# A change to a kernel

A Trainium2 kernel in raw Bass. Each change is traced through the code before it is run; then its result is given, and at the end why.

## The inputs

From the reference program:

~~~python
D_MODEL = 1024
BATCH = 1
SEQ = 1024
DEPTH = 1
N_HEADS = 8
HEAD_DIM = 64
ATT_WIDTH = N_HEADS * HEAD_DIM
PATTERNS = ((128, 1), (512, 4), (2048, 16))
SSM_GROUPS = 16
SSM_GROUP_CH = 16
SSM_WIDTH = SSM_GROUPS * SSM_GROUP_CH
SSM_STATE = 64
D_FF = 2048
CONV_W = 3
IN_WIDTH = 3 * ATT_WIDTH + SSM_WIDTH + 2 * D_MODEL
EPS = 1e-6
NEG_INF = -1e30
CHUNK = 128
A_GROUPS = 8
A_WIDTH = 512
A_HEAD = A_WIDTH // A_GROUPS
B_WIDTH = 512
CONV_WIDTH = 3
C_WIDTH = 512
POOL_WINDOWS = (2, 4, 8, 16)
C_GROUP = C_WIDTH // len(POOL_WINDOWS)
IN_TOTAL = 3 * A_WIDTH + 4 * B_WIDTH + 2 * C_WIDTH + 3 * D_MODEL
RMS_EPS = 1e-6
LN_EPS = 1e-5
_first_inputs = second_inputs
_narrow_inputs = second_inputs
_drawn_inputs = setup_inputs
def setup_inputs(seed=0):
    out = dict(first_inputs(seed))
    for name, value in second_inputs(seed + 1).items():
        if name != "x":
            out[name + "_2"] = value
    return out
def setup_inputs(seed=0):
    import zlib
    import numpy as np
    out = dict(_drawn_inputs(seed))
    spreads = {}
    factors = {'g_mix': 8.0,
     'b_gate': 8.0,
     'a_re': 64.0,
     'a_im': 46.8,
     'log_dt': 55.544,
     'b_re': 64.0,
     'b_im': 57.88,
     'c_re': 64.0,
     'c_im': 58.752,
     'b_glu': 8.0,
     'g_ffn': 5.034,
     'b_conv': 7.328}
    for name, (base, spread) in spreads.items():
        noise = np.random.default_rng([zlib.crc32(name.encode()), seed]).standard_normal(out[name].shape)
        drawn = base * np.exp(spread * noise) if base else spread * noise
        out[name] = __import__('jax').numpy.asarray(drawn.astype(out[name].dtype))
    for name, factor in factors.items():
        out[name] = (out[name] * factor).astype(out[name].dtype)
    return out
~~~

## The kernel

This version passes the check below. Parts that the changes do not touch are left out, as marked.

~~~python
from contextlib import ExitStack, contextmanager
import numpy as np
import concourse.bass as bass
from concourse import mybir
ACT = mybir.ActivationFunctionType
ALU = mybir.AluOpType
F32 = mybir.dt.float32
F32R = mybir.dt.float32r
P = 128
T = 1024
D = 1024
KD = D // P
HALF = 512
NB = 256
HEADS, HD = 8, 64
# ... lines 16 to 21 left out
CHUNK = 8
NCH = T // CHUNK
LOGC = 3
FF = 2048
CONV = 3
W2 = 512
K2 = W2 // P
# ... lines 29 to 33 left out
MASKED = -1e30
N_US, N_QKV, N_GATE, N_PROJ, N_OUT, N_FFN = 0, 1, 7, 15, 19, 23
N_V2, N_S, N_P, N_WO, N_END = 55, 57, 85, 97, 101
# ... lines 37 to 42 stand in the diff
UNITS = ([(kind, 0, p) for p in range(1, 8) for kind in ("fa", "fv")]
         + [("gate", g, j) for g in range(2) for j in range(4)]
         + [("xc", 0, 0), ("zc", 0, 0), ("gate", 2, 0), ("xc", 0, 1), ("gate", 2, 1), ("zc", 0, 1), ("gate", 2, 2)]
# ... lines 46 to 49 left out
UNIT_OF = {u: n for n, u in enumerate(UNITS)}
# ... lines 51 to 59 left out
PREP_STEPS = 24
S5_DVE = dict(zeros_ready=1, krylov_ready=2, ct_ready=4, read_out_ready=5, bu_read=6, x_ready=8, y_read=9, y_gated=11, y_low=13)
S5_ACT = dict(dt_ready=1, turn_ready=3, drive_ready=4, taps_ready=6, yc_ready=7, y_active=9, sig_ready=11, y_high=13)
def unit_of(i):
    return N_F + i if i < NF else N_S + i - NF
def blocks_before(n):
    return min(max(n - N_F, 0), NF) + min(max(n - N_S, 0), NS - NF)
def units_before(n):
# ... lines 68 to 74 stand in the diff
    return sum(KIND[i] == "gate" for i in range(n % 2, n + 1, 2))
ROWS_A = dict(b_ada=48, g_mix=8, b_gate=16, g_ffn=8, b_conv=16, c=8, a_re=8, a_im=8, d_skip=2, b_glu=2,
# ... lines 77 to 79 left out
    at, out = 0, {}
# ... lines 81 to 84 left out
AHEAD = 3
# ... lines 86 to 122 left out
def build(nc, a, out):
    ctx = ExitStack()
    with ctx:
        base = -(-nc.sbuf_base // 512) * 512
        kib = 1024
        def at(name, shape, offset, dt=F32):
            return nc.alloc_sbuf_tensor_at(name, shape, dt, offset=base + offset)
        fence = ctx.enter_context(nc.sbuf_tensor("fence", [P, (nc.sbuf_top - base) // 4], F32))
        act_h = at("act_h", [P, KD, T], 0, F32R)
        act_l = at("act_l", [P, KD, T], 32 * kib, F32R)
        w_h = at("w_h", [P, 2, KD, NB], 64 * kib, F32R)
        w_l = at("w_l", [P, 2, KD, NB], 80 * kib, F32R)
        in2_h = at("in2_h", [P, 4, T], 96 * kib, F32R)
        in2_l = at("in2_l", [P, 4, T], 112 * kib, F32R)
        raw = at("raw", [P, 2, KD, NB], 128 * kib)
# ... lines 138 to 148 left out
        mod = keep("mod", [P, 48])
# ... lines 150 to 153 left out
        late = spot[0]
# ... lines 155 to 181 left out
        h_t = at("h_t", [P, KD, T], 160 * kib)
# ... lines 183 to 241 left out
        two, three = 159 * kib, 191 * kib
        assert spot[0] <= two, spot[0] / kib
        vg = at("vg", [P, QB, W2], three)
        merged = at("merged", [P, KD, T], two)
        w7_h = at("w7_h", [P, NPRE, KD // 2, P], 64 * kib, F32R)
        w7_l = at("w7_l", [P, NPRE, KD // 2, P], 80 * kib, F32R)
        sums_s = at("sum1", [P, KD // 2, P], 78 * kib), at("sum2", [P, KD // 2, P], 94 * kib)
        sums_f = at("sum1_f", [P, KD // 2, P], late), at("sum2_f", [P, KD // 2, P], late + 2 * kib)
        tsum = [at("tb12", [P, KD // 2, 4, HALF], 96 * kib, F32R), at("tb34", [P, KD // 2, 4, HALF], two, F32R)]
        tsum_f = [at("tb12_f", [P, KD // 2, 4, HALF], 96 * kib), at("tb34_f", [P, KD // 2, 4, HALF], two)]
        quads = at("quads", [P, 2, KD, T], 0)
# ... lines 253 to 258 stand in the diff
        o_sq = at("o_sq", [P, LAST_C * P], 96 * kib)
        o_ssq = at("o_ssq", [P, 5, QB], 104 * kib)
        tiles = [(h, qb) for h in range(HEADS) for qb in range(QB - 1, -1, -1)]
        NT = len(tiles)
        NH = QB
        STAGED = 5
# ... lines 265 to 278 left out
        ps = ctx.enter_context(nc.psum_tensor("ps", [P, 4, T], F32))
# ... lines 280 to 285 left out
        f_d = nc.dram_tensor("f_scratch", [2, 2 * KD, P, T], F32).ap()
# ... lines 287 to 306 left out
        def pair(name, n=2):
            return [ctx.enter_context(nc.semaphore(f"{name}{i}")) for i in range(n)]
        ada_in, w_in_, ws_in = pair("ada_in"), pair("w_in"), pair("ws_in")
# ... lines 310 to 312 left out
        x_in, dt_in = pair("x_in", QB // 2), ctx.enter_context(nc.semaphore("dt_in"))
        ada0_in, x2_out = pair("ada0_in", len(ADA_PARTS)), pair("x2_out")
        c_in = ctx.enter_context(nc.semaphore("c_in"))
        f_out, h2_out = (s["s5_in"], 16 * 7), (s["s5_store"], 16 * (3 + 2 * CHUNK))
        f_in = (s["u_in"], 16 * CHUNK), (s["s5_load"], 16 * (CHUNK + 2))
        h2_back = (s["y_in"], 16 + 64), (s["y_spill"], 64), (s["vec_in"], 32)
        hs_in, sg_in, op_in, g2_out, sig_in = x_in[0:3], x_in[3], ada0_in[4], ada0_in[0:2], ada0_in[2:4]
# ... lines 320 to 322 left out
        def later(count):
            return 32 + count
        def beyond(sem, count):
# ... lines 326 to 333 stand in the diff
        def col_a(name, j=0, n=1):
            return cols_a[:, at_a[name] + j:at_a[name] + j + n]
        def col_b(name, j=0, n=1):
            return cols_b[:, at_b[name] + j:at_b[name] + j + n]
        def weights(name, col, n=NB, row=0, k=KD):
            w = a[name][0]
            return w[row:row + k * P, :].rearrange("(k p) n -> p k n", p=P)[:, :, col]
        def raw_of(n):
            return raw[:, 0 if N_GATE + 1 < n < N_PROJ + 2 else n % 2]
        def slot(i):
            return ps[:, i, :]
# ... lines 345 to 348 left out
        def bank_of(n, name):
            i = 4 * (n % 2) + "abed".index(name)
# ... lines 351 to 356 stand in the diff
            return h_streams[b][:]
        def first_of(c):
            return tsum_f[0][:, c // 2, 2 * (c % 2), :]
        def second_of(c):
            return tsum_f[0][:, c // 2, 2 * (c % 2) + 1, :]
        def quarter_of(i):
            return i // 2, slice(HALF * (i % 2), HALF * (i % 2) + HALF)
# ... lines 364 to 399 left out
        def _(sp):
# ... lines 401 to 410 left out
            def first(k, col):
                sp.dma_start(raw[:, k, :, :], weights("w_in", bass.ds(col, NB))).then_inc(w_in_[k], 16)
            def first_chunks(lo, hi, done):
                sp.dma_start(raw[:, 0, lo:hi, :],
                             weights("w_in", bass.ds(3 * ATT, NB), row=lo * P, k=hi - lo)).then_inc(done, 16)
# ... lines 416 to 422 left out
            sp.dma_start(h_d[KD - 2:KD].rearrange("c p t -> p c t"), h_t[:, KD - 2:KD, :]).then_inc(h_top_out[0], 16)
            first(1, 0)
            for m, name in enumerate(("b_re", "b_im")):
                sp.dma_start(b_in[:, m], a[name][0].rearrange("(t g) n c -> (g n) t c", g=2)).then_inc(s["s5_in"], 16)
            for m, name in enumerate(("c_re", "c_im")):
# ... lines 428 to 430 left out
            sp.dma_start(w_glu[:], a["w_glu"][0].rearrange("(k p) n -> p k n", p=P)).then_inc(s["s5_in"], 16)
            sp.dma_start(h_d[0:KD - 2].rearrange("c p t -> p c t"), h_t[:, 0:KD - 2, :]).then_inc(s["h_out"], 16)
# ... lines 433 to 439 stand in the diff
                else:
                    sp.wait_ge(s["w_split"], splits_before(n - 1))
                sp.sem_inc(s["passed"], 1)
                sp.dma_start(raw_of(n)[:, 0:kc, :],
                             weights(name, bass.ds(col, NB), row=row, k=kc)).then_inc(w_in_[k], 16)
# ... lines 445 to 489 left out
            def head(h):
                e, row = h % 2, slice(HD * (h % 2), HD * (h % 2) + HD)
# ... lines 492 to 608 left out
            def load_down(j):
                n, q = N_D + j, j // 4
                load(n, n % 2, "w_down", j % 4 * NB, row=q * W2, kc=K2)
# ... lines 612 to 616 left out
            def f_back(q, hl, dst, tok=slice(0, T)):
                sp.dma_start(dst.bitcast(F32), f_d[hl, 4 * q:4 * q + 4, :, tok].rearrange("c p t -> p c t"))\
                  .then_inc(f_in[q % 2][0], 16)
            for j in range(4):
                load_up(j)
            for n in range(NF):
# ... lines 623 to 626 left out
                if n == NF - 1:
                    sp.wait_ge(*beyond(f_out, 32 * (KD - 1)))
                    for th in range(2):
                        sp.wait_ge(s["prod_done"], NPRE * n + 1 + th)
# ... lines 631 to 633 left out
                elif KIND[n] == "fa":
                    f_store(UNITS[n][2] - 1)
            sp.wait_ge(s["prod_done"], NPRE * (NF - 1) + 5)
            sp.wait_ge(*beyond(h2_out, 32))
            def h_back2(i, c):
                sp.dma_start(h_t[:, c, :], h2_d[c].rearrange("c p t -> p c t")).then_inc(h2_back[i][0], 16)
            for i in range(2):
                h_back2(i, slice(2 * i, 2 * i + 2))
            load_down(2)
# ... lines 643 to 650 stand in the diff
                load_down(j)
# ... lines 652 to 664 stand in the diff
            for h in range(2):
                for c in range(K2):
# ... lines 667 to 788 left out
        def _(pool):
# ... lines 790 to 818 left out
                pool_step = Steps(pool, s["staged"])
# ... lines 820 to 853 left out
            stage_step = Steps(pool, s["staged"])
# ... lines 855 to 891 left out
            def unit_weights(i):
                n = unit_of(i)
                w = raw[:, n % 2]
                w11, w12, w21, w22 = (w[:, k:KD:2, P * h:P * h + P] for h in range(2) for k in range(2))
                sum1, sum2 = sums_f if i < NF else sums_s
                pool.wait_ge(w_in_[n % 2], 16 * (n // 2 + 1))
                if i:
                    pool.wait_ge(s["w7_done"], NPRE * i)
                    pool.wait_ge(s["sum_done"], 4 * i)
                if i == NF:
                    pool.wait_ge(s["gemm"], units_before(N_V2) + 3)
                nc.gpsimd.tensor_tensor(sum1[:], w21, w22, ALU.add).then_inc(s["sum_done"], 1)
                pool.wait_ge(s["sum_done"], 4 * i + 1)
                nc.gpsimd.tensor_tensor(sum2[:], sum1[:], w11, ALU.subtract).then_inc(s["sum_done"], 1)
                nc.gpsimd.tensor_tensor(w21, w11, w21, ALU.subtract).then_inc(s["sum_done"], 1)
                pool.wait_ge(s["sum_done"], 4 * i + 3)
                for o, x in enumerate((sum2[:], w11, sum1[:], w22, w21, w12, w12)):
                    if o == 6:
                        pool.wait_ge(s["w7_done"], NPRE * i + 6)
                        nc.gpsimd.tensor_tensor(w12, w12, sum2[:], ALU.subtract).then_inc(s["sum_done"], 1)
                        pool.wait_ge(s["sum_done"], 4 * i + 4)
                    pool.wait_ge(s["w7_high"], NPRE * i + o + 1)
                    nc.gpsimd.tensor_tensor(w7_l[:, SLOTS[o]], x, w7_h[:, SLOTS[o]].bitcast(F32), ALU.subtract)\
                      .then_inc(s["w7_done"], 1)
            def single_behind(n, m, i, kc):
                pool.wait_ge(s["prod_done"], NPRE * (i - 1) + (5 if m else 2))
# ... lines 918 to 926 stand in the diff
                late_half_first(n)
            for i in range(NF, NS):
# ... lines 929 to 952 left out
        def _(pe):
# ... lines 954 to 970 left out
            def product_pair(slots, k, kc, high, low, ready, base=0, split=None, head=None, within={}):
                for c in range(kc):
# ... lines 973 to 985 left out
                    for i in range(4):
# ... lines 987 to 992 left out
                        for p, (w, x) in enumerate(((w_h, high), (w_h, low), (w_l, high))):
                            last = nc.tensor.matmul(slot(slots[cg])[:, tok], w[:, k, c, P * cg:P * cg + P], x[:, c, tok],
                                                    start=(c == 0 and p == 0), stop=(c == kc - 1 and p == 2),
                                                    skip_group_check=True)
                        if c == kc - 1 and i % 2:
                            last.then_inc(s["gemm"], 1)
            def rows_chunk(dst, k, t0, t, c):
                tok = slice((t0 + t) * P, (t0 + t + 1) * P)
                for p, (w, x) in enumerate(((w_h, act_h), (w_h, act_l), (w_l, act_h))):
                    last = nc.tensor.matmul(dst[:, NB * t:NB * t + NB], x[:, c, tok], w[:, k, c, :],
                                            start=(c == 0 and p == 0), stop=(c == KD - 1 and p == 2),
                                            skip_group_check=True)
# ... lines 1005 to 1010 left out
            def split_done(n):
                pe.wait_ge(s["w_split"], splits_before(n) + 1)
# ... lines 1013 to 1224 left out
            def values(u):
# ... lines 1226 to 1240 left out
                for j in range(2):
                    first, second = 4 * u + 2 * j, 4 * u + 2 * j + 1
# ... lines 1243 to 1294 left out
            for cg in range(2):
                product(slot(2 + cg), 0, cg, KD, act_h, act_l).then_inc(s["gemm"], 1)
            for th in range(2):
                for u in range(4):
                    if th == 0:
                        split_done(N_OUT + 2 + u // 2)
# ... lines 1301 to 1306 left out
                    product_half(slot(u), 1 - u // 2, u % 2, KD, act_h, act_l, th, after=after)\
                        .then_inc(s["gemm"] if th else s["first_half"], 1)
            def seventh(n, o, bank, high, low, first, ready=None):
# ... lines 1310 to 1316 stand in the diff
                                                skip_group_check=True)
                last.then_inc(s["prod_done"], 1)
            def quarter_tokens(x, odd, th):
                return lambda c: x[:, 2 * c + odd, HALF * th:HALF * th + HALF]
            def sums(i, hl):
                return lambda c: tsum[i // 2][:, c, 2 * (i % 2) + hl, :]
# ... lines 1323 to 1328 left out
            def unit(n, early=0):
                fresh = n in (0, NF)
# ... lines 1331 to 1390 left out
            product_half(slot(0), 1, 0, KD, act_h, act_l, 1, each=s["u_ready"], base=U_FFN + KD).then_inc(s["gemm"], 1)
            product_half(slot(1), 1, 1, KD, act_h, act_l, 1).then_inc(s["gemm"], 1)
            product_half(slot(2), 0, 0, KD, act_h, act_l, 1).then_inc(s["gemm"], 1)
            product(slot(3), 0, 1, KD, act_h, act_l).then_inc(s["gemm"], 1)
            for n in range(NF):
                unit(n)
            def down_half(dst, q, cg, k, th, rest=None, after={}):
                tok = slice(HALF * th, HALF * th + HALF)
                for c in range(K2):
                    if rest is not None and c == K2 // 2:
                        split_done(rest)
                    high, low = down_operand(q, c, tok)
                    for p, (w, x) in enumerate(((w_h, high), (w_h, low), (w_l, high))):
                        last = nc.tensor.matmul(dst[:, tok], w[:, k, c, P * cg:P * cg + P], x,
                                                start=(c == 0 and p == 0), stop=(c == K2 - 1 and p == 2))
# ... lines 1406 to 1418 stand in the diff
                    else:
                        pe.wait_ge(s["down_read"], AHEAD + 8 * q + u - 3)
# ... lines 1421 to 1426 stand in the diff
                for u in range(4, KD):
                    n = N_D + 12 + u // 2
                    after = {}
                    if th == 0:
                        if u == 4:
                            pe.wait_ge(s["down_read"], AHEAD + 8 * 3 + 1)
# ... lines 1433 to 1442 left out
            def rows_of(h, b, t):
                bank = V2_BANKS[h][t]
                return ps[:, bank // 2, HALF * (bank % 2) + NB * b:HALF * (bank % 2) + NB * b + NB]
            def rows_tile(h, b, t, c):
                tok = slice((4 * h + t) * P, (4 * h + t + 1) * P)
                for p, (w, x) in enumerate(((w_h, act_h), (w_h, act_l), (w_l, act_h))):
                    last = nc.tensor.matmul(rows_of(h, b, t), x[:, c, tok], w[:, 1 - b, c, :],
                                            start=(c == 0 and p == 0), stop=(c == KD - 1 and p == 2),
                                            skip_group_check=True)
# ... lines 1452 to 1494 left out
            def branch_product(m, cg):
                dst = slot(2 * (m % 2) + cg)
                for th in range(2):
                    for c in range(K2):
                        high, low = operand(m // 4, c, th)
# ... lines 1500 to 1565 left out
        def _(act):
# ... lines 1567 to 1771 left out
            def weights_high(i, o):
                n = unit_of(i)
                w = raw[:, n % 2]
                w11, w12, w21, w22 = (w[:, k:KD:2, P * h:P * h + P] for h in range(2) for k in range(2))
                sum1, sum2 = sums_f if i < NF else sums_s
                src, need = ((sum2[:], 2), (w11, 0), (sum1[:], 2), (w22, 0), (w21, 3), (w12, 0), (w12, 4))[o]
                act.wait_ge(w_in_[n % 2], 16 * (n // 2 + 1))
                if need:
                    act.wait_ge(s["sum_done"], 4 * i + need)
                if i == 0:
                    act.wait_ge(s["gemm"], units_before(N_FFN) + (2 if o < 3 else 4))
                elif i == NF:
                    act.wait_ge(s["gemm"], units_before(N_V2) + (3 if o < 3 else 4))
                else:
                    act.wait_ge(s["prod_done"], NPRE * (i - 1) + o + 1)
                A.activation(w7_h[:, SLOTS[o]], src, ACT.Copy).then_inc(s["w7_high"], 1)
            def part(n, i, func, sem, dst=None):
                if i == 0:
                    act.wait_ge(s["prod_done"], NPRE * n + 6)
                    act.wait_ge(s["r_done"], n + 1)
                    A.activation(dst if dst is not None else quad(n, 0), bank_of(n, "a"), func).then_inc(s["c11_act"], 1)
                    act.wait_ge(s["c11_act"], n + 1 - units_of(TIMES_FIRST, n))
                    return
                act.wait_ge(s["c_done"], 3 * n + {3: 1, 2: 2, 1: 3}[i])
# ... lines 1796 to 1802 stand in the diff
                if o == 0:
                    act.wait_ge(s["prod_done"], NPRE * n + 2)
                    if n not in (0, 1, NF, NF + 1):
                        act.wait_ge(*released(n - 2))
                    A.activation(quad(n, 0), bank_of(n, "a"), ACT.Copy).then_inc(s["p_copied"], 1)
                else:
                    act.wait_ge(s["prod_done"], NPRE * n + 3)
                    A.activation(quad(n, 3), bank_of(n, "e"), ACT.Copy).then_inc(s["p_copied"], 1)
            def conv_first(p, cg):
                c = 2 * p + cg
                if p:
                    act.wait_ge(*beyond(f_out, 32 * p))
# ... lines 1815 to 1840 left out
            for n in range(NF):
# ... lines 1842 to 1879 left out
                if kind == "fa":
                    act.wait_ge(*row_free(n))
                    part(n, 0, ACT.Copy, None, r3[:, 0, 0:HALF])
# ... lines 1883 to 1887 left out
                    f_high(p, 1)
                if more:
# ... lines 1890 to 1895 stand in the diff
                A.activation(slot(c % 4)[:, tok] if c else acc[:], h_t[:, c, tok], ACT.Square).then_inc(s["sq_ready"], 1)
            def h_out2(half):
                act.wait_ge(s["down_read"], AHEAD + 24 + (12 if half else 4))
                act.dma_start(x2_d[4 * half:4 * half + 4].rearrange("c p t -> p c t"), h_t[:, 4 * half:4 * half + 4, :])\
                   .then_inc(x2_out[half], 16)
            def root2(th, src):
                act.wait_ge(s["sums_ready"], 3 + th)
                A.activation(stat[:, 0, 4 * th:4 * th + 4], src, ACT.Sqrt, scale=1.0 / D, bias=eps_sq[:])\
# ... lines 1904 to 1913 left out
            norm_high(U_IN2, slice(0, HALF), lambda c: norm_buf[c % 2], None,
                      {1: lambda: square2(5, 1), 3: lambda: square2(6, 1), 5: lambda: square2(7, 1)},
                      place=first_of)
# ... lines 1917 to 1945 left out
            for n in range(NF, NS):
# ... lines 1947 to 1969 left out
                def place(i):
# ... lines 1971 to 2004 left out
        def _(dve):
# ... lines 2006 to 2218 left out
                v.tensor_copy(prob_t_of(t)[:, 0:HALF], slot(2)[:, 0:HALF]).then_inc(s["ptc0"], 1)
# ... lines 2220 to 2329 left out
            def add_square(c, th=None):
# ... lines 2331 to 2334 left out
                src = sq[:, c % 2, tok] if c < 4 else slot(c % 4)[:, tok]
# ... lines 2336 to 2360 left out
            sum_step = Steps(dve, s["t_sum"])
            def token_sums(phase, b):
                first, x11, x12, x21, x22 = tsum_f[1], *(tsum_f[0][:, b, i, :] for i in range(4))
                t3, t4 = first[:, b, 1, :], first[:, b, 3, :]
                if phase:
                    dve.wait_ge(x2_out[b // 2], 16)
                else:
                    dve.wait_ge(*beyond(h2_out, 32))
                sum_step(v.tensor_tensor(t3, x22, x12, ALU.subtract))
                sum_step(v.tensor_tensor(x12, x12, x11, ALU.subtract))
# ... lines 2371 to 2377 stand in the diff
                if n not in (0, 1, NF, NF + 1):
                    dve.wait_ge(*released(n - 2))
                dve.wait_ge(s["prod_done"], NPRE * n + 2)
                dve.wait_ge(s["p_copied"], 2 * n + 1)
                v.tensor_tensor(quad(n, 1), bank_of(n, "b"), quad(n, 0), ALU.add).then_inc(s["q_done"], 1)
            def out_of(n, i):
                if KIND[n] in ROWS_FIRST:
                    cg, tok = quarter_of(i)
                    return r3[:, cg, tok]
                return quad(n, i)
            def middle(n):
                dve.wait_ge(s["prod_done"], NPRE * n + 5)
# ... lines 2390 to 2397 left out
            def last_sum(n):
                dve.wait_ge(s["prod_done"], NPRE * n + 7)
# ... lines 2400 to 2415 left out
            def conv_rest(p, cg):
                dve.wait_ge(s["acc_ready"], 2 * p + 2 - cg)
                a, row = r3[:, cg, :], r3[:, 2 + cg, :]
                for j in range(1, CONV):
                    ins = v.scalar_tensor_tensor(row[:, j:T], a[:, 0:T - j], col_b("w_conv", j * (FF // P) + 2 * p + cg), row[:, j:T],
# ... lines 2421 to 2466 left out
                if kind == "fv":
                    multiplied(n, 2, 1, last=True)
# ... lines 2469 to 2475 stand in the diff
                        dve.wait_ge(*beyond(h2_back[u // 2], 16))
                    if u == 0:
                        dve.wait_ge(s["down_read"], AHEAD + 8 * q)
                    v.scalar_tensor_tensor(h_t[:, u, :], slot(u % 4), mod[:, 5 * KD + u:5 * KD + u + 1], h_t[:, u, :],
                                           ALU.mult, ALU.add).then_inc(s["down_read"], 1)
                    if last and u == 1:
                        dve.wait_ge(s["sq_ready"], 13)
# ... lines 2483 to 2488 stand in the diff
                 .then_inc(s["sq_used"], 1)
            def add_squares(c):
# ... lines 2491 to 2498 left out
            def residual2(u, th):
# ... lines 2500 to 2502 left out
                else:
                    dve.wait_ge(s["gemm"], base_d + 8 * 3 + u + 1)
                v.scalar_tensor_tensor(h_t[:, u, tok], slot(u % 4)[:, tok], mod[:, 5 * KD + u:5 * KD + u + 1], h_t[:, u, tok],
                                       ALU.mult, ALU.add).then_inc(s["down_read"], 1)
            def root_on_diagonal(count, row, cols, d):
# ... lines 2508 to 2515 stand in the diff
            step(v.tensor_scalar(final_sq[:], final_sq[:], RMS_EPS, None, ALU.add))
            quarter(3, True)
# ... lines 2518 to 2533 left out
            dve.wait_ge(s["gemm"], units_before(N_V2))
# ... lines 2535 to 2545 left out
            def normalised_rows(tiles):
# ... lines 2547 to 2550 left out
                for t in tiles:
# ... lines 2552 to 2554 left out
                    ins = v.tensor_tensor(vg[:, t, :], vg[:, t, :], ln_b[:], ALU.add)
# ... lines 2556 to 2566 left out
            def window_sums(c, levels):
# ... lines 2568 to 2575 left out
                for j in levels:
                    h = 2**j
                    src, dst = r3[:, 3 - j % 2 if j else c % 2, :], r3[:, 2 + j % 2, :]
                    step(v.tensor_copy(dst[:, 0:h], src[:, 0:h]))
                    step(v.tensor_tensor(dst[:, h:T], src[:, h:T], src[:, 0:T - h], ALU.add))
            def windows(c):
                x, src = r3[:, c % 2, :], r3[:, 2 + c % 2, :]
# ... lines 2583 to 2600 left out
            def gated_rows(n, row):
                kinds = ("z", "zb", "zc")
                dve.wait_ge(s["c11_act"], n + 1 - units_of(TIMES_FIRST, n))
                for i, (q, count) in enumerate(((0, 0), (3, 1), (2, 2), (1, 3))):
                    if count:
                        dve.wait_ge(s["z_act"], 3 * (units_of(kinds, n) - 1) + count)
                    ins = times(n, row, q)
# ... lines 2608 to 2769 left out
~~~

## The check

Each version is built for the chip and then run in the instruction-level simulator with its race detector on. The run must end, and the outputs must be finite and agree with the reference within bounds. A version can fail by a data race, a semaphore race, a deadlock, NaN or inf, wrong values, a read of memory that it has not written, or a refusal by the build. The simulator fills memory that was never written with NaN and refuses most reads of bytes that still belong to an earlier tile.

## Change 1, to the kernel above

~~~diff
--- before.py
+++ after.py
@@ -37,6 +37,7 @@
 N_F = N_FFN + 2
 NF = 14
 N_D = N_F + NF
+N_DB, DB = N_D + 4, 4
 NS, NPRE = NF + N_P - N_S, 7
 SLOTS = (4, 5, 6, 0, 1, 2, 3)
 T_ORDER = (2, 0, 1, 3)
@@ -68,7 +69,7 @@
     n -= blocks_before(n)
     return 2 * n if n <= N_PROJ else 30 + 4 * (n - N_PROJ) if n <= N_OUT else 2 * n + 8
 def splits_before(n):
-    return n - blocks_before(n)
+    return n - blocks_before(n) - min(max(n - N_DB, 0), DB)
 def units_of(kinds, n):
     return sum(k in kinds for k in KIND[:n + 1])
 def same_side(n):
@@ -253,6 +254,7 @@
         h_streams = [at(f"h_stream{b}", [P, 2, HALF], (68 + 8 * b) * kib) for b in range(4)]
         diag_f = at("diag_f", [P, QB // 2, P], 192 * kib)
         r3 = at("r3", [P, 4, T], three)
+        block_quads = at("block_quads", [P, 2, 4, HALF], three)
         y_t = at("y_t", [P, KD, T], 160 * kib)
         o_row = at("o_row", [P, 2, D], 192 * kib)
         g_row = at("g_row", [P, D], 200 * kib)
@@ -326,8 +328,11 @@
             return sem[0], sem[1] + count
         rden_out, rden_in, rden_ready, o_norm = (s["const_in"], 16), (s["h_out"], 16), (s["colt_read"], 1), (s["c_ready"], 6)
         h_top_out, y_back = (s["y_in"], 0), (s["y_in"], 16)
+        block_low, block_high, block_sum = (s["staged"], PREP_STEPS + STAGED * HEADS), (s["p_ready"], NT), (s["pt1"], NT // 2)
+        block_prod, block_copy, block_step = (s["s_ready"], NT), (s["ptshort"], NT // 2), (s["ptc0"], NT // 2)
+        f_first = (s["y_spill"], 64 + 16)
         w_first, wst_masked = (s["wst_masked"], 0), (s["wst_masked"], 2)
-        op_ready = (op_in, later(64)), beyond(f_in[0], 64 + 32 + 32), (op_in, later(64 + 32))
+        op_ready = (op_in, later(64)), beyond(f_in[0], 64 + 64 + 32 + 32), (op_in, later(64 + 32))
         at_a, n_a = places(ROWS_A)
         at_b, n_b = places(ROWS_B)
         assert n_a == P
@@ -351,6 +356,30 @@
             return ps[:, i // 2, HALF * (i % 2):HALF * (i % 2) + HALF]
         def extra_of(n):
             return slot(2 * (n % 2) + 1)
+        def block_weights(n):
+            w = raw[:, n % 2]
+            w11, w12, w21, w22 = (w[:, k:K2:2, P * h:P * h + P] for h in range(2) for k in range(2))
+            return w11, w12, w21, w22, *(w[:, K2 + i, :].rearrange("p (b n) -> p b n", b=2) for i in range(4))
+        def block_sources(n):
+            w11, w12, w21, w22, sum1, less1, sum2, less2 = block_weights(n)
+            return sum2, w11, sum1, w22, less1, w12, less2
+        def block_place(w, n, o):
+            return w[:, n % 2, o, :].rearrange("p (b n) -> p b n", b=2)
+        def block_bank(j, name):
+            i = 4 * (j % 2) + "abed".index(name)
+            return ps[:, i // 2, HALF * (i % 2):HALF * (i % 2) + HALF]
+        def block_quad(j, i):
+            return block_quads[:, j % 2, i, :]
+        def block_part(b, k):
+            return 4 * b + 2 * k + 1
+        def block_tokens(hl, i, b):
+            if i < 2:
+                return tsum[0][:, 2 * b + i, hl, :]
+            return (act_h, act_l)[hl][:, 4 * b + 1 if i == 2 else 4 + 2 * b, HALF:T]
+        def block_full(i, b):
+            if i < 2:
+                return tsum_f[0][:, 2 * b + i, 1, :]
+            return quads[:, 1, 4 * b + 1 if i == 2 else 4 + 2 * b, HALF:T]
         def quad(n, i):
             return quads[:, n % 2, 2 * i, HALF:T]
         def h_stream(b):
@@ -433,7 +462,9 @@
             for sem in [s[n] for n in RAISED] + gate_out:
                 sp.sem_inc(sem, AHEAD)
             def load(n, k, name, col, row=0, kc=KD):
-                if N_F <= n - 2 < N_D or N_S <= n - 2 < N_P:
+                if N_DB <= n - 2 < N_DB + DB:
+                    sp.wait_ge(*beyond(block_low, NPRE * (n - 2 - N_DB + 1)))
+                elif N_F <= n - 2 < N_D or N_S <= n - 2 < N_P:
                     sp.wait_ge(s["w7_done"], NPRE * blocks_before(n - 1))
                 elif N_GATE + 1 < n < N_PROJ + 2:
                     sp.wait_ge(s["w_split"], splits_before(n))
@@ -643,8 +674,10 @@
             f_store(KD - 1)
             load_down(3)
             sp.wait_ge(s["prod_done"], NPRE * NF)
-            for hl in range(2):
-                f_back(1, hl, (act_h, act_l)[hl][:, 1:KD:2, :])
+            for b, done in enumerate((f_first[0], f_in[1][0])):
+                for hl in range(2):
+                    sp.dma_start((act_h, act_l)[hl][:, 4 * b + 1:4 * b + 4:2, :].bitcast(F32),
+                                 f_d[hl, 4 + 2 * b:6 + 2 * b].rearrange("c p t -> p c t")).then_inc(done, 16)
             sp.wait_ge(*beyond(f_out, 32 * KD))
             h_back2(2, slice(4, KD))
             for j in range(4, 7):
@@ -652,13 +685,19 @@
             base_d = units_before(N_D)
             sp.wait_ge(s["gemm"], base_d + KD)
             sp.wait_ge(s["x_used"], NF // 2)
-            for hl in range(2):
-                f_back(2, hl, (act_h, act_l)[hl][:, 0:KD:2, :])
-            load_down(7)
-            sp.wait_ge(s["gemm"], base_d + KD + 1)
+            def f_third(c, tok):
+                for hl in range(2):
+                    sp.dma_start((act_h, act_l)[hl][:, 2 * c:2 * c + 3:2, tok].bitcast(F32),
+                                 f_d[hl, 8 + c:10 + c, :, tok].rearrange("c p t -> p c t")).then_inc(f_in[0][0], 16)
+            f_third(0, slice(0, T))
+            f_third(2, slice(0, HALF))
+            for j in range(7, 10):
+                load_down(j)
+            sp.wait_ge(s["gemm"], base_d + 2 * KD)
+            f_third(2, slice(HALF, T))
             for hl in range(2):
                 f_back(3, hl, (in2_h, in2_l)[hl][:])
-            for j in range(8, 16):
+            for j in range(10, 16):
                 load_down(j)
             sp.dma_start(ln_g[:], a["ln_g_2"].partition_broadcast(P).rearrange("p a n -> p (a n)")).then_inc(s["late_in"], 16)
             sp.dma_start(ln_b[:], a["ln_b_2"].partition_broadcast(P).rearrange("p a n -> p (a n)")).then_inc(s["late_in"], 16)
@@ -918,9 +957,17 @@
                 split(n, n % 2, 16 * (n // 2 + 1), None, kc)
             for i in range(NF):
                 unit_weights(i)
+            def block_lows(j):
+                n = N_DB + j
+                for o, x in enumerate(block_sources(n)):
+                    pool.wait_ge(*beyond(block_high, NPRE * j + o + 1))
+                    nc.gpsimd.tensor_tensor(block_place(w_l, n, o), x, block_place(w_h, n, o).bitcast(F32), ALU.subtract)\
+                      .then_inc(block_low[0], 1)
             for j in range(16):
                 if j < 2:
                     single_behind(N_D + j, j, NF, K2)
+                elif N_DB <= N_D + j < N_DB + DB:
+                    block_lows(N_D + j - N_DB)
                 else:
                     single(N_D + j, K2)
             for n in (N_V2, N_V2 + 1):
@@ -1310,7 +1357,7 @@
                 pe.wait_ge(s["w7_done"], NPRE * n + o + 1)
                 for c in range(KD // 2):
                     if ready is not None:
-                        pe.wait_ge(s["t_low"], (16 if n >= NF else 0) + 4 * c + ready)
+                        pe.wait_ge(s["t_low"], (24 if n >= NF else 0) + 4 * c + ready)
                     for p, (w, x) in enumerate(((w7_h, high), (w7_h, low), (w7_l, high))):
                         last = nc.tensor.matmul(bank_of(n, bank), w[:, SLOTS[o], c, :], x(c),
                                                 start=(first and c == 0 and p == 0), stop=(c == KD // 2 - 1 and p == 2),
@@ -1406,13 +1453,52 @@
                     if c in after:
                         after[c]()
                 return last
-            for q in range(4):
-                for u in range(4 if q == 3 else KD):
+            def block_product(j, o, bank, high, low, first, ready=None):
+                n = N_DB + j
+                pe.wait_ge(*beyond(block_low, NPRE * j + o + 1))
+                for b in range(2):
+                    if ready is not None:
+                        pe.wait_ge(s["t_low"], 16 + 4 * b + ready)
+                    for p, (w, x) in enumerate(((w_h, high), (w_h, low), (w_l, high))):
+                        last = nc.tensor.matmul(block_bank(j, bank), w[:, n % 2, o, P * b:P * b + P], x(b),
+                                                start=(first and b == 0 and p == 0), stop=(b == 1 and p == 2),
+                                                skip_group_check=True)
+                if o < NPRE - 1:
+                    last.then_inc(block_prod[0], 1)
+                else:
+                    last.then_inc(s["gemm"], 2)
+            def block_plain(x, k, th):
+                return lambda b: x[:, block_part(b, k), HALF * th:HALF * th + HALF]
+            def block_sums(i, hl):
+                return lambda b: block_tokens(hl, i, b)
+            def block_unit(j):
+                def bank_free(drained, step):
+                    if j < 2:
+                        pe.wait_ge(s["down_read"], AHEAD + 2 * j + drained)
+                    else:
+                        pe.wait_ge(*beyond(block_step, 9 * (j - 2) + step))
+                fresh = j == 0
+                bank_free(5, 2)
+                block_product(j, 0, "b", block_sums(1, 0), block_sums(1, 1), True, 3 if fresh else None)
+                bank_free(5, 7)
+                block_product(j, 1, "a", block_plain(act_h, 0, 0), block_plain(act_l, 0, 0), True)
+                bank_free(6, 8)
+                block_product(j, 2, "e", block_sums(0, 0), block_sums(0, 1), True, 2 if fresh else None)
+                bank_free(6, 4)
+                block_product(j, 3, "d", block_sums(3, 0), block_sums(3, 1), True, 4 if fresh else None)
+                pe.wait_ge(*beyond(block_step, 9 * j + 1))
+                block_product(j, 4, "b", block_sums(2, 0), block_sums(2, 1), False, 1 if fresh else None)
+                pe.wait_ge(*beyond(block_copy, 2 * j + 1))
+                block_product(j, 5, "a", block_plain(act_h, 1, 0), block_plain(act_l, 1, 0), False)
+                pe.wait_ge(*beyond(block_copy, 2 * j + 2))
+                block_product(j, 6, "e", block_plain(act_h, 1, 1), block_plain(act_l, 1, 1), False)
+            def plain_quarter(q, units):
+                for u in units:
                     n = N_D + 4 * q + u // 2
                     if u % 2 == 0:
                         split_done(n)
                     if u == 0:
-                        pe.wait_ge(*beyond(f_in[q % 2], 32 + 32 * (q // 2) + (0 if q % 2 else 32)))
+                        pe.wait_ge(*beyond(f_in[q % 2], 64))
                     if q == 0 and u < 4:
                         pe.wait_ge(s["c_done"], 3 * (NF - 1 + u // 2))
                         c11_out(NF - 2 + u // 2)
@@ -1421,6 +1507,22 @@
                     for th in range(2):
                         last = down_half(slot(u % 4), q, u % 2, n % 2, th)
                     last.then_inc(s["gemm"], 1)
+            plain_quarter(0, range(KD))
+            for j in range(DB):
+                block_unit(j)
+            for th in range(2):
+                pe.wait_ge(*beyond(f_in[0], 64 + 64 + 32 * th))
+                for u in range(4):
+                    n = N_D + 8 + u // 2
+                    if th == 0:
+                        if u % 2 == 0:
+                            split_done(n)
+                        pe.wait_ge(*beyond(block_step, 9 * (2 + u // 2) + 7 + u % 2))
+                    last = down_half(slot(u), 2, u % 2, n % 2, th)
+                    if th:
+                        last.then_inc(s["gemm"], 1)
+            plain_quarter(2, range(4, KD))
+            plain_quarter(3, range(4))
             def spread(count, dst, d):
                 everywhere(count, dst, d).then_inc(s["rstd_ready"], 1)
             for th in range(2):
@@ -1796,7 +1898,7 @@
                 A.activation(dst if dst is not None else quad(n, i), quad(n, i), func).then_inc(sem, 1)
             def sums_high(phase, b):
                 for j, i in enumerate(T_ORDER):
-                    act.wait_ge(s["t_sum"], 16 * phase + 4 * b + (1, 2, 4, 4)[j])
+                    act.wait_ge(s["t_sum"], 28 * phase + 4 * b + (1, 2, 4, 4)[j])
                     A.activation(tsum[i // 2][:, b, 2 * (i % 2), :], tsum_f[i // 2][:, b, 2 * (i % 2) + 1, :], ACT.Copy)\
                      .then_inc(s["t_high"], 1)
             def copies(n, o):
@@ -1890,6 +1992,36 @@
                     weights_high(n + 1, 6)
             for cg in range(2):
                 f_high(KD - 1, cg)
+            def block_sums_high(b):
+                for j, i in enumerate(T_ORDER):
+                    act.wait_ge(s["t_sum"], 16 + 6 * b + (3, 4, 6, 6)[j])
+                    A.activation(block_tokens(0, i, b), block_full(i, b), ACT.Copy).then_inc(s["t_high"], 1)
+            def block_weights_high(j):
+                n = N_DB + j
+                act.wait_ge(w_in_[n % 2], 16 * (n // 2 + 1))
+                for o, x in enumerate(block_sources(n)):
+                    if (3, 0, 1, 0, 2, 0, 4)[o]:
+                        act.wait_ge(*beyond(block_sum, 4 * j + (3, 0, 1, 0, 2, 0, 4)[o]))
+                    if j < 2 or o == NPRE - 1:
+                        act.wait_ge(s["gemm"], units_before(n - 1))
+                    else:
+                        act.wait_ge(*beyond(block_prod, (NPRE - 1) * (j - 2) + o + 1))
+                    A.activation(block_place(w_h, n, o), x, ACT.Copy).then_inc(block_high[0], 1)
+            def block_copies(j):
+                if j < 2:
+                    act.wait_ge(*beyond(f_out, 32 * KD))
+                for i, (bank, place, step) in enumerate((("a", 0, 2), ("e", 3, 5))):
+                    act.wait_ge(*beyond(block_prod, (NPRE - 1) * j + 2 + i))
+                    if j >= 2:
+                        act.wait_ge(*beyond(block_step, 9 * (j - 2) + step))
+                    A.activation(block_quad(j, place), block_bank(j, bank), ACT.Copy).then_inc(block_copy[0], 1)
+            for b in range(2):
+                block_sums_high(b)
+            block_weights_high(0)
+            for j in range(DB):
+                block_copies(j)
+                if j + 1 < DB:
+                    block_weights_high(j + 1)
             def square2(c, th=None):
                 tok = slice(0, T) if th is None else slice(HALF * th, HALF * th + HALF)
                 act.wait_ge(s["down_read"], AHEAD + 24 + c + 1 + (4 if th else 0))
@@ -2371,7 +2503,7 @@
                 sum_step(v.tensor_tensor(x22, x22, x12, ALU.subtract))
                 sum_step(v.tensor_tensor(t4, x22, x21, ALU.subtract))
                 for j, i in enumerate(T_ORDER):
-                    dve.wait_ge(s["t_high"], 16 * phase + 4 * b + j + 1)
+                    dve.wait_ge(s["t_high"], 24 * phase + 4 * b + j + 1)
                     v.tensor_tensor(tsum[i // 2][:, b, 2 * (i % 2) + 1, :], tsum_f[i // 2][:, b, 2 * (i % 2) + 1, :],
                                     tsum[i // 2][:, b, 2 * (i % 2), :].bitcast(F32), ALU.subtract).then_inc(s["t_low"], 1)
             def from_first(n):
@@ -2469,7 +2601,71 @@
             for cg in range(2):
                 f_low(KD - 1, cg)
             base_d = units_before(N_D)
-            def quarter(q, last):
+            def block_token_sums(b):
+                dve.wait_ge(*beyond(f_in[1] if b else f_first, 32))
+                x11, x12, x21, x22 = (tsum_f[0][:, 2 * b + k, th, :] for k in range(2) for th in range(2))
+                t3, t4 = (block_full(i, b) for i in (2, 3))
+                for k in range(2):
+                    row = block_part(b, k)
+                    ins = v.tensor_tensor(tsum_f[0][:, 2 * b + k, 0:2, :].rearrange("p h t -> p (h t)"),
+                                          act_h[:, row, :].bitcast(F32), act_l[:, row, :].bitcast(F32), ALU.add)
+                    if k:
+                        sum_step(ins)
+                    else:
+                        ins.then_inc(s["t_sum"], 1)
+                        sum_step.n += 1
+                sum_step(v.tensor_tensor(t3, x22, x12, ALU.subtract))
+                sum_step(v.tensor_tensor(x12, x12, x11, ALU.subtract))
+                sum_step(v.tensor_tensor(x22, x22, x12, ALU.subtract))
+                sum_step(v.tensor_tensor(t4, x22, x21, ALU.subtract))
+            def block_tokens_low(b):
+                for j, i in enumerate(T_ORDER):
+                    dve.wait_ge(s["t_high"], 16 + 4 * b + j + 1)
+                    v.tensor_tensor(block_tokens(1, i, b), block_full(i, b), block_tokens(0, i, b).bitcast(F32), ALU.subtract).then_inc(s["t_low"], 1)
+            def block_weight_sums(j):
+                n = N_DB + j
+                w11, w12, w21, w22, sum1, less1, sum2, less2 = block_weights(n)
+                dve.wait_ge(w_in_[n % 2], 16 * (n // 2 + 1))
+                v.tensor_tensor(sum1, w21, w22, ALU.add).then_inc(block_sum[0], 1)
+                v.tensor_tensor(less1, w11, w21, ALU.subtract).then_inc(block_sum[0], 1)
+                dve.wait_ge(*beyond(block_sum, 4 * j + 1))
+                v.tensor_tensor(sum2, sum1, w11, ALU.subtract).then_inc(block_sum[0], 1)
+                dve.wait_ge(*beyond(block_sum, 4 * j + 3))
+                v.tensor_tensor(less2, w12, sum2, ALU.subtract).then_inc(block_sum[0], 1)
+            def block_out(j):
+                def done(ins):
+                    ins.then_inc(block_step[0], 1)
+                def onto(i, src):
+                    cg, tok = quarter_of(i)
+                    c = 2 * j + cg
+                    done(v.scalar_tensor_tensor(h_t[:, c, tok], src, mod[:, 5 * KD + c:5 * KD + c + 1], h_t[:, c, tok],
+                                                ALU.mult, ALU.add))
+                dve.wait_ge(*beyond(block_prod, (NPRE - 1) * j + 2))
+                dve.wait_ge(*beyond(block_copy, 2 * j + 1))
+                done(v.tensor_tensor(block_quad(j, 1), block_bank(j, "b"), block_quad(j, 0), ALU.add))
+                dve.wait_ge(*beyond(block_prod, (NPRE - 1) * j + 5))
+                done(v.tensor_tensor(block_quad(j, 2), block_bank(j, "b"), block_quad(j, 0), ALU.add))
+                dve.wait_ge(*beyond(block_copy, 2 * j + 2))
+                dve.wait_ge(*beyond(block_step, 9 * j + 2))
+                done(v.tensor_tensor(block_quad(j, 3), block_quad(j, 2), block_quad(j, 3), ALU.add))
+                done(v.tensor_tensor(block_quad(j, 2), block_quad(j, 2), block_bank(j, "d"), ALU.subtract))
+                dve.wait_ge(*beyond(block_step, 9 * j + 3))
+                onto(3, block_quad(j, 3))
+                dve.wait_ge(*beyond(block_step, 9 * j + 4))
+                onto(2, block_quad(j, 2))
+                dve.wait_ge(*beyond(block_prod, (NPRE - 1) * j + 6))
+                onto(0, block_bank(j, "a"))
+                dve.wait_ge(s["gemm"], base_d + KD + 2 * j + 2)
+                done(v.tensor_tensor(block_quad(j, 1), block_bank(j, "e"), block_quad(j, 1), ALU.add))
+                dve.wait_ge(*beyond(block_step, 9 * j + 8))
+                onto(1, block_quad(j, 1))
+                if j + 2 < DB:
+                    block_weight_sums(j + 2)
+                dve.wait_ge(*beyond(block_step, 9 * j + 9))
+                dve.sem_inc(s["down_read"], 2)
+            behind_first = {0: lambda: block_token_sums(0), 1: lambda: block_tokens_low(0), 2: lambda: block_token_sums(1),
+                            3: lambda: block_tokens_low(1), 4: lambda: block_weight_sums(0), 5: lambda: block_weight_sums(1)}
+            def quarter(q, last, behind={}):
                 for u in range(4 if last else KD):
                     dve.wait_ge(s["gemm"], base_d + 8 * q + u + 1)
                     if q == 0 and u in (0, 2, 4):
@@ -2483,6 +2679,8 @@
                         v.tensor_scalar(acc[:], acc[:], final_sq[:, 0:1], None, ALU.mult).then_inc(s["sq_used"], 1)
                     if last and u >= 1:
                         add_squares(u)
+                    if u in behind:
+                        behind[u]()
             def add_scaled(c, th, src):
                 tok = slice(0, T) if th is None else slice(HALF * th, HALF * th + HALF)
                 v.scalar_tensor_tensor(acc[:, tok], src, final_sq[:, c:c + 1], acc[:, tok], ALU.mult, ALU.add)\
@@ -2508,8 +2706,11 @@
                 dve.wait_ge(s["std_ready"], count)
                 step(v.reciprocal(stat[:, row, cols], stat[:, row - 1, cols]))
                 on_diagonal(d, stat[:, row, cols])
-            for q in range(3):
-                quarter(q, False)
+            quarter(0, False, behind_first)
+            dve.wait_ge(s["down_read"], AHEAD + KD)
+            for j in range(DB):
+                block_out(j)
+            quarter(2, False)
             dve.wait_ge(*beyond(f_out, 32 * KD))
             step(v.tensor_tensor(gain2[:], col_b("g_final", 0, KD), col_b("norm_g_2", 0, KD), ALU.mult))
             step(v.tensor_tensor(final_sq[:], col_b("g_final", 0, KD), col_b("g_final", 0, KD), ALU.mult))
~~~

### Trace

1. Hunks in order.
- `N_DB=43, DB=4` (`N_D = 25+14 = 39`).
- `splits_before` drops the four block loads.
- `block_quads` is placed at `three`.
- Semaphores `staged, p_ready, pt1, s_ready, ptshort, ptc0, y_spill` are reused with offsets, and `op_ready` is raised by 32.
- Block helpers address `raw` rows 0..7, `w_h/w_l` rows 0..6, PSUM banks, `tb12` slots 0,1 and `act` rows.
- SP: `load` waits on `block_low`; quarter 1 is loaded in two parts, quarter 2 in three.
- Pool: `block_lows`.
- PE: `t_low` base goes 16→24; `block_unit`; quarter 2 split by `th`.
- ACT: `t_sum` base goes 16→28; block sums, weights, copies.
- DVE: `t_high` base goes 16→24; block sums, `block_out`, `behind_first`.

2. Counts first. Per `b`, `block_token_sums` makes two additions and four subtractions, 6 `t_sum`; two make 12, so 16+12 = 28 matches. `t_high` and `t_low` gain 4 per `b`, so 24 matches. `block_step` per `block_out`: quad 1, quad 2, quad 3, quad 2 again, `onto(3)`, `onto(2)`, `onto(0)`, quad 1, `onto(1)` = 9, as `9 * j` assumes. `block_prod` is 6 per unit, and the seventh product adds 2 to `gemm`, so four units add 8 = KD. `down_read` gains 2 per unit, 8 in all. These agree.

3. `load` in the block range: n=45 waits `block_low` base+7, n=48 base+28. `block_lows` waits on `block_high`, which follows ACT's read of each source, and ACT's sources follow `block_sum`. So raw slot n%2 is finished with before reload. Sum rows `K2 + i` = 4..7 lie beyond a `kc=K2` load. n=47 waits for 21, n=48 for 28, and later loads of quarter 2 use `splits_before`, which no longer counts 43..46. Nothing hangs here.

4. Weight algebra: `for h ... for k` gives w11=(h0,k0), w12=(h0,k1), w21=(h1,k0), w22=(h1,k1). Sums: sum1=w21+w22, less1=w11-w21, sum2=sum1-w11, less2=w12-sum2. Chunk 4+2b+k goes to act row 4b+2k+1, as `block_part` says. Names and writers match.

5. Token sums: SP waits `prod_done` NPRE*NF = 98 before the two quarter-1 loads, and DVE waits `f_first` or `f_in[1]` at 32, so the units no longer read `tb12` slots 0,1. x12 becomes x12-x11 in slot (2b,1), x22 becomes x22-x12 in (2b+1,1); t3 lands in `act_l` row 4b+1, second half, after its old low part was added; t4 lands in `act_l` row 4+2b, second half. Does quarter 0 still read that half row? `down_operand` is left out, so this place stays undecided.

6. PSUM for j=0: b is bank 1, a bank 0, e bank 2, d bank 3, that is slots 0 and 1. Quarter 0 last used slot 0 for u=4 and slot 1 for u=5; `bank_free(5, ...)` and `bank_free(6, ...)` wait for `down_read` AHEAD+5 and AHEAD+6. For j=1, slots 2 and 3 (u=6, 7) use AHEAD+7 and AHEAD+8. For j=2 the `block_step` thresholds 2, 7, 8, 4 follow the DVE reads of each bank, and the ACT copies of "a" and "e" precede those reads. The banks are ordered.

7. Where does `block_quads` lie? `three = 191 * kib`, shape [P,2,4,512] F32 = 16 KiB, so 191..207 KiB. Live neighbours must be placed: `h_t = at("h_t", [P, KD, T], 160 * kib)` is 8*1024*4 bytes = 32 KiB, so 160..192 KiB. The two share 191..192 KiB. In `h_t` that is row 7 (188..192 KiB), tokens 768..1023; in `block_quads` it is `[:, 0, 0, 0:256]`, the first half of `block_quad(j, 0)` for j=0 and 2.

8. Is `h_t` row 7 live then? SP waits `f_out` 32*KD and issues `h_back2(2, slice(4, KD))`, which loads rows 4..7. Quarter 0, u=7, does `v.scalar_tensor_tensor(h_t[:, u, :], slot(u % 4), ..., h_t[:, u, :]` over all 1024 tokens. Block unit 3 adds to row 7 (c = 2*3+1) with `onto(3)` and `onto(1)`, and quarter 2 adds again. So the row is live throughout. The old `r3` at the same offset was safe because it had been stored (`f_out`) before `h_back2(2, ...)` was issued.

9. Does any wait order ACT's write against the u=7 update? `block_copies(0)` waits `f_out` 32*KD and `block_prod` base+2, then writes `block_quad(0, 0)`. `block_prod` 2 comes from PE products o=0 and o=1. Their waits are `down_read` AHEAD+5 (u=0..4 done), `block_low` 1 and 2, and `t_low` 16+4b+3. The lows lead to `block_high`, then `block_sum` for j=0, issued by DVE behind u=4; ACT's `gemm` wait is `units_before(42)` = base_d+6; `t_low` comes from `block_tokens_low(1)`, behind u=3. None reaches AHEAD+8, the increment made by u=7. PE queue order places the u=7 product before o=0, but says nothing about DVE's read of that slot or its write to `h_t`. DVE's u=7 in turn waits only on `gemm` base_d+8.

10. Thus the ACT write to 191..192 KiB and the DVE read and write of `h_t[:, 7, 768:1024]` have no order. The Trainium skill's overview states that engines are independent processors joined only by semaphores, and that unsynced access to the same memory is a hazard. The `h_back2` load itself is ordered, if the left-out wait at u=4 covers `h2_back[2]` as the printed tail suggests. Even where the copy happens to follow u=7, it destroys the residual in those tokens, so values would be wrong as well.

11. `f_in[0]`, three loads. PE waits 64+64 for `f_third(0, ...)` and the first half of `f_third(2, ...)`. SP issues the second half of `f_third(2, ...)` on the same semaphore after only `gemm` base_d+2*KD, without waiting for the 128. Could its increments make up part of the 128? The printed PE wait comes after the same `gemm` count and does not precede the new increments. By the DMA page of the Trainium skill, two DMAs in flight on one semaphore can satisfy a wait before the earlier data landed. This place is reached later, after all four block units, and stays undecided.

12. Upper rows 4..6 of `w_h/w_l` share bytes with `h_streams` (68, 76, 84, 92 KiB); the users of `h_stream` are left out, so nothing is concluded there. Each block vector operation takes at most one PSUM tensor (`block_bank` beside an SBUF quad), and Pool touches only SBUF, so operands are legal.

13. Ranking: the overlap of `block_quads` with `h_t` row 7 is met in the first block unit, on every schedule unordered between ACT and DVE; the `f_in[0]` count comes later. The forecast is a data race reported between `block_copies(0)` and the quarter 0 update of `h_t` row 7, with wrong values the likely result if the overlap went unreported.

Verdict before the run: it fails with a data race (chance of passing: 4 in 100).

### Result

The version read memory that it had not written, or went out of bounds.

~~~text
RuntimeError: Attempt to read data for sbuf tensor h_t_89 (id: 47) accessed memory that's potentially conflicting with
  - block_quads_177 (line 130, 
~~~

## Trying a fix

Steps 7 to 10 found this fault: `h_t_89` is `h_t`, `block_quads_177` is `block_quads`, and they share 191 to 192 KiB. The message is cut after `line 130`. The repair needs 16 KiB free throughout the block units; step 11's count and the similar `y_spill` count get an added wait too.

~~~diff
--- before.py
+++ after.py
@@ -255,5 +255,4 @@
         diag_f = at("diag_f", [P, QB // 2, P], 192 * kib)
         r3 = at("r3", [P, 4, T], three)
-        block_quads = at("block_quads", [P, 2, 4, HALF], three)
         y_t = at("y_t", [P, KD, T], 160 * kib)
         o_row = at("o_row", [P, 2, D], 192 * kib)
@@ -370,5 +369,5 @@
             return ps[:, i // 2, HALF * (i % 2):HALF * (i % 2) + HALF]
         def block_quad(j, i):
-            return block_quads[:, j % 2, i, :]
+            return tsum_f[0][:, i, 2 + j % 2, :]
         def block_part(b, k):
             return 4 * b + 2 * k + 1
@@ -675,4 +674,5 @@
             load_down(3)
             sp.wait_ge(s["prod_done"], NPRE * NF)
+            sp.wait_ge(*beyond(h2_back[1], 16))
             for b, done in enumerate((f_first[0], f_in[1][0])):
                 for hl in range(2):
@@ -695,5 +695,7 @@
                 load_down(j)
             sp.wait_ge(s["gemm"], base_d + 2 * KD)
+            sp.wait_ge(*beyond(f_in[0], 64 + 64))
             f_third(2, slice(HALF, T))
+            sp.wait_ge(*beyond(block_step, 9 * DB))
             for hl in range(2):
                 f_back(3, hl, (in2_h, in2_l)[hl][:])
~~~

Slots 2 and 3 of `tb12` hold eight pieces apart from the token sums in slots 0 and 1. `block_prod` puts their first writes behind quarter 0, and SP now waits for all 36 `block_step` counts before loading `in2_h` and `in2_l` there. The added DMA waits need only loads already issued. The risk lies in left-out users of `tb12`, and of `h_streams` over the upper weight rows, which the first fault may have hidden. Chance of passing: 66 in 100.

The patched version passed the check.

The run confirms that the overlap with `h_t` is cured; the patched version was not run on a chip. That `tb12` slots 2 and 3 are free rests on left-out lines. "the similar `y_spill` count" is false: behind u=0 DVE waits for 112 on `y_spill`, before its wait for 80, so that added wait is extra order. The load of `in2_h` can no longer overlap the end of `block_out(3)`. No run tested the two semaphore hunks alone.

## Why change 1 failed

The deciding rule is the checker's: bytes that still belong to another tensor may not be read by most instructions, DVE's here included. On every schedule `block_out(3)` breaks it: `onto(3)` reads row 7, tokens 512..1023, after unit 2's copy, though u=7 may have met the bytes first. Before the change, `r3` at `three` was protected because its rows are stored (`f_out`) before `h_back2(2, slice(4, KD))` reloads row 7.

A chip would be harmed: the code overwrites a live residual.

The trace in hindsight. Steps 7 and 8 found the cause; step 13 misjudged how it is met. It ranked a reported data race first and wrong values next, without applying the check's stated refusal to read bytes held by an earlier tile. The race needed the detector to speak first, while the refused read was certain to come if nothing stopped the run before it.

Step 1 misreads one hunk: `op_ready` goes from `64 + 32 + 32` to `64 + 64 + 32 + 32`, a rise of 64 and not 32. Step 8 also errs: `onto(1)` updates row 6. Since `quarter_of(i)` gives `i // 2`, row 7 takes `onto(3)` and `onto(2)`. Step 10 calls the wait at u=4 left out, but `if q == 0 and u in (0, 2, 4):` and `beyond(h2_back[u // 2], 16)` are printed; that load is ordered.

Step 11's shared count on `f_in[0]` stays undecided. The failing run did not report it. The patched version makes SP wait for those increments first, so its pass does not show whether the check would have.

To carry over. When a change puts a new buffer at a hand-picked offset, add up its end points against every buffer live at that time; if a later read through the old name must meet the new buffer's bytes on every schedule, and is of the kind that the checker refuses, as most are, expect the checker's refusal of that read if nothing stops the run before it.
